# Nine-slot raw weight ring for the expert stream, with the MoE scratch buffers relocated to make room

A Trainium2 kernel in raw Bass, reviewed for correctness before it was run.

## The reference

~~~python
import math
import jax, jax.numpy as jnp
from jax import lax
import numpy as np
D_MODEL = 1024
BATCH = 1
SEQ = 512
DEPTH = 1
CHUNK = 64
Q_BLOCK = 128
ROPE_THETA = 500000.0
NORM_EPS = 1e-6
A_HEADS = 8
A_HEAD_DIM = 64
IDX_HEADS = 8
IDX_DIM = 64
TOPK_KEYS = 256
B_HEADS = 4
B_QK_DIM = 64
B_V_DIM = 2 * B_QK_DIM
ROT_DIM = A_HEAD_DIM // 4
N_EXPERTS = 32
TOP_EXPERTS = 4
D_EXPERT = 1024
SWIGLU_LIMIT = 7.0
SWIGLU_ALPHA = 1.702
MOE_BLOCK = 128
SPLITS = (A_HEADS * A_HEAD_DIM,
          A_HEAD_DIM,
          A_HEAD_DIM,
          IDX_HEADS * IDX_DIM,
          IDX_DIM,
          IDX_HEADS,
          B_HEADS * 2 * B_QK_DIM,
          B_HEADS * 2 * B_QK_DIM,
          B_HEADS * B_V_DIM)
D_IN = sum(SPLITS)
SPLIT_OFFSETS = np.cumsum(SPLITS)[:-1].tolist()
D_MIX = A_HEADS * A_HEAD_DIM + B_HEADS * B_V_DIM
kernel_name = 'hybrid_dsa_diffattn_moe_block'
def rms_norm(x, g):
    x32 = x.astype(jnp.float32)
    y = x32 * lax.rsqrt(jnp.mean(x32 * x32, axis=-1, keepdims=True) + NORM_EPS)
    return (y * g.astype(jnp.float32)).astype(x.dtype)
def rope_tables(positions):
    inv_freq = ROPE_THETA ** (-jnp.arange(0, ROT_DIM, 2, dtype=jnp.float32) / ROT_DIM)
    ang = positions.astype(jnp.float32)[..., None] * inv_freq
    return jnp.cos(ang), jnp.sin(ang)
def partial_rope(x, cos, sin):
    half = ROT_DIM // 2
    c = cos[:, :, None, :]
    s = sin[:, :, None, :]
    x1 = x[..., :half].astype(jnp.float32)
    x2 = x[..., half:ROT_DIM].astype(jnp.float32)
    rot = jnp.concatenate([x1 * c - x2 * s, x2 * c + x1 * s], axis=-1).astype(x.dtype)
    return jnp.concatenate([rot, x[..., ROT_DIM:]], axis=-1)
def to_blocks(t):
    b, s = t.shape[:2]
    return jnp.moveaxis(t.reshape(b, s // Q_BLOCK, Q_BLOCK, *t.shape[2:]), 1, 0)
def from_blocks(t):
    nb, b, qb = t.shape[:3]
    return jnp.moveaxis(t, 0, 1).reshape(b, nb * qb, *t.shape[3:])
def dsa_mixer(q, k, v, qi, ki, wi, k_sel):
    s_len = q.shape[1]
    key_chunk = jnp.arange(s_len) // CHUNK
    kv = jnp.concatenate([k, v], axis=-1)
    def block(args):
        bi, qb, qib, wib = args
        q_chunk = (bi * Q_BLOCK + jnp.arange(Q_BLOCK)) // CHUNK
        admissible = key_chunk[None, :] <= q_chunk[:, None]
        rel = jax.nn.relu(jnp.einsum('bqhd,bsd->bqhs', qib, ki).astype(jnp.float32))
        score = jnp.einsum('bqhs,bqh->bqs', rel, wib.astype(jnp.float32))
        score = jnp.where(admissible[None], score, -jnp.inf)
        _, idx = lax.top_k(score, k_sel)
        valid = key_chunk[idx] <= q_chunk[None, :, None]
        kv_sel = jax.vmap(lambda kvb, ib: kvb[ib])(kv, idx)
        k_sel_, v_sel = kv_sel[..., :A_HEAD_DIM], kv_sel[..., A_HEAD_DIM:]
        logits = jnp.einsum('bqhd,bqkd->bqhk', qb, k_sel_).astype(jnp.float32) * (A_HEAD_DIM ** -0.5)
        logits = jnp.where(valid[:, :, None, :], logits, -jnp.inf)
        p = jax.nn.softmax(logits, axis=-1).astype(v.dtype)
        return jnp.einsum('bqhk,bqkd->bqhd', p, v_sel)
    nb = s_len // Q_BLOCK
    out = lax.map(block, (jnp.arange(nb), to_blocks(q), to_blocks(qi), to_blocks(wi)))
    return from_blocks(out)
def diff_mixer(q1, q2, k1, k2, v, lam, lam_init, g_subln):
    s_len = q1.shape[1]
    key_chunk = jnp.arange(s_len) // CHUNK
    scale = B_QK_DIM ** -0.5
    def block(args):
        bi, q1b, q2b = args
        q_chunk = (bi * Q_BLOCK + jnp.arange(Q_BLOCK)) // CHUNK
        mask = (key_chunk[None, :] <= q_chunk[:, None])[None, None]
        s1 = jnp.einsum('bqhd,bshd->bhqs', q1b, k1).astype(jnp.float32) * scale
        s2 = jnp.einsum('bqhd,bshd->bhqs', q2b, k2).astype(jnp.float32) * scale
        p1 = jax.nn.softmax(jnp.where(mask, s1, -jnp.inf), axis=-1)
        p2 = jax.nn.softmax(jnp.where(mask, s2, -jnp.inf), axis=-1)
        a = (p1 - lam * p2).astype(v.dtype)
        return jnp.einsum('bhqs,bshd->bqhd', a, v)
    nb = s_len // Q_BLOCK
    o = from_blocks(lax.map(block, (jnp.arange(nb), to_blocks(q1), to_blocks(q2))))
    return rms_norm(o, g_subln) * (1.0 - lam_init)
def moe(h, w_router, b_router, w_gu, b_gu, w_down, b_down):
    b, s, d = h.shape
    n = b * s
    hf = h.reshape(n, d)
    logits = (hf @ w_router + b_router).astype(jnp.float32)
    top_vals, top_idx = lax.top_k(logits, TOP_EXPERTS)
    gates = jax.nn.softmax(top_vals, axis=-1)
    nk = n * TOP_EXPERTS
    flat_e = top_idx.reshape(-1)
    flat_tok = jnp.repeat(jnp.arange(n, dtype=jnp.int32), TOP_EXPERTS)
    flat_g = gates.reshape(-1)
    order = jnp.argsort(flat_e)
    e_sorted = flat_e[order]
    tok_sorted = flat_tok[order]
    g_sorted = flat_g[order]
    counts = jnp.bincount(flat_e, length=N_EXPERTS)
    padded = ((counts + MOE_BLOCK - 1) // MOE_BLOCK) * MOE_BLOCK
    start = jnp.cumsum(counts) - counts
    pend = jnp.cumsum(padded)
    pstart = pend - padded
    dest = pstart[e_sorted] + (jnp.arange(nk) - start[e_sorted])
    n_blocks = -(-(nk + N_EXPERTS * (MOE_BLOCK - 1)) // MOE_BLOCK)
    m = n_blocks * MOE_BLOCK
    slot_tok = jnp.full((m,), n, dtype=jnp.int32).at[dest].set(tok_sorted)
    slot_g = jnp.zeros((m,), jnp.float32).at[dest].set(g_sorted)
    block_expert = jnp.minimum(
        jnp.searchsorted(pend, jnp.arange(n_blocks) * MOE_BLOCK, side='right'), N_EXPERTS - 1)
    h_pad = jnp.concatenate([hf, jnp.zeros((1, d), hf.dtype)], axis=0)
    def expert_block(args):
        tok, g, e = args
        xb = h_pad[tok]
        gu = xb @ w_gu[e] + b_gu[e]
        glu = jnp.minimum(gu[:, :D_EXPERT], SWIGLU_LIMIT)
        lin = jnp.clip(gu[:, D_EXPERT:], -SWIGLU_LIMIT, SWIGLU_LIMIT)
        act = glu * jax.nn.sigmoid(SWIGLU_ALPHA * glu) * (lin + 1.0)
        return (act @ w_down[e] + b_down[e]) * g[:, None].astype(h.dtype)
    ys = lax.map(expert_block, (slot_tok.reshape(n_blocks, MOE_BLOCK),
                                slot_g.reshape(n_blocks, MOE_BLOCK), block_expert))
    out = jax.ops.segment_sum(ys.reshape(m, d), slot_tok, num_segments=n + 1)[:n]
    return out.reshape(b, s, d).astype(h.dtype)
def setup_inputs(seed: int = 0) -> dict:
    key = jax.random.key(seed)
    ks = jax.random.split(key, 24)
    f32 = jnp.float32
    L = DEPTH
    nrm = lambda k, shape, scale: jax.random.normal(k, shape, f32) * scale
    gain = lambda k, shape: 1.0 + 0.02 * jax.random.normal(k, shape, f32)
    x = jax.random.normal(ks[0], (BATCH, SEQ, D_MODEL), f32)
    offsets = jax.random.randint(ks[1], (BATCH, 1), 0, 4096) * CHUNK
    positions = (offsets + jnp.arange(SEQ)[None, :]).astype(jnp.int32)
    return {
        'x': x,
        'positions': positions,
        'g_attn': gain(ks[2], (L, D_MODEL)),
        'w_in': nrm(ks[3], (L, D_MODEL, D_IN), D_MODEL ** -0.5),
        'g_qa': gain(ks[4], (L, A_HEAD_DIM)),
        'g_ka': gain(ks[5], (L, A_HEAD_DIM)),
        'g_idx_k': gain(ks[6], (L, IDX_DIM)),
        'lambda_q1': nrm(ks[7], (L, B_QK_DIM), 0.1),
        'lambda_k1': nrm(ks[8], (L, B_QK_DIM), 0.1),
        'lambda_q2': nrm(ks[9], (L, B_QK_DIM), 0.1),
        'lambda_k2': nrm(ks[10], (L, B_QK_DIM), 0.1),
        'g_qb': gain(ks[11], (L, B_QK_DIM)),
        'g_kb': gain(ks[12], (L, B_QK_DIM)),
        'g_subln': gain(ks[13], (L, B_V_DIM)),
        'w_o': nrm(ks[14], (L, D_MIX, D_MODEL), D_MIX ** -0.5),
        'g_ffn': gain(ks[15], (L, D_MODEL)),
        'w_router': nrm(ks[16], (L, D_MODEL, N_EXPERTS), D_MODEL ** -0.5),
        'b_router': nrm(ks[17], (L, N_EXPERTS), 0.01),
        'w_gu': nrm(ks[18], (L, N_EXPERTS, D_MODEL, 2 * D_EXPERT), D_MODEL ** -0.5),
        'b_gu': nrm(ks[19], (L, N_EXPERTS, 2 * D_EXPERT), 0.02),
        'w_down': nrm(ks[20], (L, N_EXPERTS, D_EXPERT, D_MODEL), D_EXPERT ** -0.5),
        'b_down': nrm(ks[21], (L, N_EXPERTS, D_MODEL), 0.02),
    }
def reference(x, positions, g_attn, w_in, g_qa, g_ka, g_idx_k, lambda_q1, lambda_k1,
              lambda_q2, lambda_k2, g_qb, g_kb, g_subln, w_o, g_ffn, w_router, b_router,
              w_gu, b_gu, w_down, b_down):
    b, s, _ = x.shape
    k_sel = min(TOPK_KEYS, s // 4)
    cos, sin = rope_tables(positions)
    for layer in range(DEPTH):
        lam_init = 0.8 - 0.6 * math.exp(-0.3 * layer)
        h = rms_norm(x, g_attn[layer])
        proj = h @ w_in[layer]
        aq, ak, av, iq, ik, iw, bq, bk, bv = jnp.split(proj, SPLIT_OFFSETS, axis=-1)
        aq = partial_rope(rms_norm(aq.reshape(b, s, A_HEADS, A_HEAD_DIM), g_qa[layer]), cos, sin)
        ak = partial_rope(rms_norm(ak, g_ka[layer])[:, :, None], cos, sin)[:, :, 0]
        iq = partial_rope(iq.reshape(b, s, IDX_HEADS, IDX_DIM), cos, sin)
        ik = partial_rope(rms_norm(ik, g_idx_k[layer])[:, :, None], cos, sin)[:, :, 0]
        iw = iw * ((IDX_HEADS * IDX_DIM) ** -0.5)
        y_a = dsa_mixer(aq, ak, av, iq, ik, iw, k_sel).reshape(b, s, A_HEADS * A_HEAD_DIM)
        bq = bq.reshape(b, s, B_HEADS, 2, B_QK_DIM)
        bk = bk.reshape(b, s, B_HEADS, 2, B_QK_DIM)
        q1 = partial_rope(rms_norm(bq[:, :, :, 0], g_qb[layer]), cos, sin)
        q2 = partial_rope(rms_norm(bq[:, :, :, 1], g_qb[layer]), cos, sin)
        k1 = partial_rope(rms_norm(bk[:, :, :, 0], g_kb[layer]), cos, sin)
        k2 = partial_rope(rms_norm(bk[:, :, :, 1], g_kb[layer]), cos, sin)
        bv = bv.reshape(b, s, B_HEADS, B_V_DIM)
        lam = (jnp.exp(jnp.sum(lambda_q1[layer].astype(jnp.float32) * lambda_k1[layer].astype(jnp.float32)))
               - jnp.exp(jnp.sum(lambda_q2[layer].astype(jnp.float32) * lambda_k2[layer].astype(jnp.float32)))
               + lam_init)
        y_b = diff_mixer(q1, q2, k1, k2, bv, lam, lam_init, g_subln[layer]).reshape(b, s, B_HEADS * B_V_DIM)
        x = x + jnp.concatenate([y_a, y_b], axis=-1) @ w_o[layer]
        x = x + moe(rms_norm(x, g_ffn[layer]), w_router[layer], b_router[layer],
                    w_gu[layer], b_gu[layer], w_down[layer], b_down[layer])
    return x
_drawn_inputs = setup_inputs
def setup_inputs(seed=0):
    import zlib
    import numpy as np
    out = dict(_drawn_inputs(seed))
    spreads = {}
    factors = {'g_qa': 4.275,
     'g_ka': 6.712,
     'lambda_k2': 12.84,
     'b_gu': 5.723,
     'b_down': 6.583,
     'b_router': 3.193,
     'g_kb': 2.79}
    for name, (base, spread) in spreads.items():
        noise = np.random.default_rng([zlib.crc32(name.encode()), seed]).standard_normal(out[name].shape)
        drawn = base * np.exp(spread * noise) if base else spread * noise
        out[name] = __import__('jax').numpy.asarray(drawn.astype(out[name].dtype))
    for name, factor in factors.items():
        out[name] = (out[name] * factor).astype(out[name].dtype)
    return out
~~~

## The kernel before

This version passed the check below.

Parts that the change does not touch are left out, as marked.

~~~python
import math
from contextlib import ExitStack
import numpy as np
import concourse.bass as bass
from concourse import mybir
ALU = mybir.AluOpType
ACT = mybir.ActivationFunctionType
AX = mybir.AxisListType
F32 = mybir.dt.float32
F32R = mybir.dt.float32r
BF16 = mybir.dt.bfloat16
I32 = mybir.dt.int32
U32 = mybir.dt.uint32
P = 128
SEQ, D = 512, 1024
T = SEQ // P
KD = D // P
CHUNK = 64
ROPE_THETA = 500000.0
EPS = 1e-6
HA, HI, HB, HD = 8, 8, 4, 64
ROT = HD // 4
HALF = ROT // 2
TOPK = min(256, SEQ // 4)
E, TOPE, DE = 32, 4, 1024
LIMIT, ALPHA = 7.0, 1.702
LAM_INIT = 0.8 - 0.6 * math.exp(0.0)
FAR = 2 ** 14
INV_FREQ = np.array([ROPE_THETA ** (-j / ROT) for j in range(0, ROT, 2)]).astype(np.float32)
ROUND_BY = 1.5 * 2.0 ** 23
TWO_PI = (201 / 32, 253 / 128 * 2.0 ** -10, 2 * math.pi - 201 / 32 - 253 / 128 * 2.0 ** -10)
PI_BELOW = 3.1415925
MASKED = -1e30
TAKEN = -3e38
O_AQ, O_AK, O_AV, O_IQ = 0, 512, 576, 640
O_IK, O_IW, O_BQ, O_BK, O_BV = 1152, 1216, 1224, 1736, 2248
CHUNKS = [("iq", [(O_IQ, 512)]), ("kvi", [(O_IK, 72), (O_AK, 128)]), ("aq", [(O_AQ, 512)]),
          ("bq", [(O_BQ, 512)]), ("bk", [(O_BK, 512)]), ("bv", [(O_BV, 512)])]
CH = {c[0]: i for i, c in enumerate(CHUNKS)}
C_IW, C_AV = 64, 136
WO = len(CHUNKS)
WIDTH = [sum(n for _, n in c[1]) for c in CHUNKS] + [512, 512]
FIRST, REST = (2, 3), (0, 1)
ITEMS = [(0, t) for t in (2, 3, 1)] + [(c, t) for c in range(1, len(CHUNKS)) for t in range(T)]
ITEM_NO = {it: u for u, it in enumerate(ITEMS)}
ROUNDS_TOPK = TOPK // 8
PARTS = 4
ATTEND_AT = {14: 2, 15: 2, 16: 2, 17: 2, 18: 3, 19: 3, 20: 3, 21: 3, 22: 4}
# ... lines 49 to 58 left out
UNITS = 16 * T
NO = {unit(n): n for n in range(UNITS)}
def product_of(n):
    if not 0 <= n < UNITS:
        return None
    t, j = unit(n)
# ... lines 65 to 67 left out
LATE = {13: [("mix_a", 0)], 21: [("mix_a", 1)],
# ... lines 69 to 79 left out
def make_plan():
# ... lines 81 to 102 left out
    def lower():
        split = [st[1] for st in plan if st[0] == "w_lo"]
        ready = [st[1] for st in plan if st[0] == "w_hi" and st[1] not in split]
        if plan[-1][0] == "w_hi":
            ready = ready[:-1]
        plan.extend(("w_lo", m) for m in ready[:1])
    def attend(n):
# ... lines 110 to 132 left out
        for st in LATE.get(n, []):
# ... lines 134 to 136 left out
            if st == ("turn_y", T - 1, 0):
                plan.extend((kind, h) for h in range(2) for kind in ("bias_hi", "bias_lo"))
    attended = list(range(max(LATE) + 1))
    n_items = len(ITEMS)
    first_kv = ITEM_NO[(CH["kvi"], 0)]
    for s in range(n_items + 3):
# ... lines 143 to 148 left out
        def not_bk(name):
            return name not in ("bk", "bv")
        def only_bk(name):
            return name == "bk"
# ... lines 153 to 186 left out
PLAN = make_plan()
def number(kinds, count=lambda st: 1):
    at, out = 0, {}
    for st in PLAN:
        if st[0] in kinds:
            out[st] = at
            at += count(st)
    out["all"] = at
    return out
def turns_in(st):
    if st[0] == "turn_heads":
        name = CHUNKS[ITEMS[st[1]][0]][0]
        return {"iq": 2, "aq": 2, "bq": 2, "kvi": 1, "bk": 4}[name]
    return {"turn_h": 1, "turn_p": 1, "turn_y": 1, "turn_x1": 2, "route": 1}[st[0]]
TURN = number(("turn_h", "turn_heads", "turn_p", "turn_y", "turn_x1", "route"), turns_in)
SPLIT = number(("turn_h", "turn_y"), turns_in)
SCORE = number(("iscore", "score"))
PROD = number(("turn_p",))
COMBO = number(("combine",))
REL_PRODS = 2 * HA + HB
HEADED = [u for u in range(len(ITEMS)) if has_heads(u)]
NORMED = [u for u in HEADED if CHUNKS[ITEMS[u][0]][0] != "iq"]
N_TOPK_SCORES = HI * (T - 1)
NG, ND = KD, KD // 2
NCH = NG + ND
PER_ROUND = NCH * E
RAW, HL = 8, 4
LEAD = 2
GLU_TOP = LIMIT / (1.0 + math.exp(-ALPHA * LIMIT))
ROUNDS = SEQ // P
FIXED = 3
NARROW = sorted([4 * a + b for a in range(7) for b in (3, 4)] + [30])
WIDE = E - len(NARROW)
HALFP = P // 2
NOWHERE = 1.0e4
def narrow(j):
    return j in NARROW
def build(nc, x, positions, g_attn, w_in, g_qa, g_ka, g_idx_k, lambda_q1, lambda_k1,
          lambda_q2, lambda_k2, g_qb, g_kb, g_subln, w_o, g_ffn, w_router, b_router,
          w_gu, b_gu, w_down, b_down, out):
    with ExitStack() as ctx:
        at = {"free": 16512}
        def place(name, shape, dt, offset=None):
            size = int(np.prod(shape[1:])) * mybir.dt.size(dt)
            size = -(-size // 32) * 32
            if offset is None:
                offset = at["free"]
                at["free"] += size
            return nc.alloc_sbuf_tensor_at(name, shape, dt, offset=offset).ap()
        def sem(name):
            return ctx.enter_context(nc.semaphore(name))
        base = at["free"]
        W0 = place("W0", [P, 2, KD, 512], F32R)
        QA = place("QA", [P, HA, SEQ], F32R)
        W1 = place("W1", [P, 2, KD, 512], F32R)
        HT = place("HT", [P, 2, KD, SEQ], F32R)
        QB = place("QB", [P, 2 * HB, SEQ], F32R)
        KAI = place("KAI", [P, 2, 2, SEQ], F32R)
        stk = place("stk", [P, 2, 8, P], F32R)
        WR = place("WR", [P, 4, 1024], F32)
        VB = place("VB", [P, T, 512], F32)
        VA = place("VA", [P, T, HD], F32)
# ... lines 249 to 253 left out
        yA = place("yA", [P, 2, 512], F32)
        kept = at["free"]
        xs = place("xs", [P, T, D], F32, offset=base + 32768)
        squares = place("squares", [P, T, D], F32, offset=base + 49152)
        KB = W0
        IQ = QB
        Ew = raw
        PT = sq
        y = WR[:, 0, :]
        def yA_of(t):
            return yA[:, t, :] if t < 2 else y[:, 0:512]
        def yB_of(t):
            return y[:, 0:512] if t == 1 else y[:, 512:1024]
        def heads_yB(t):
            return yB_of(t).rearrange("p (h d) -> p h d", h=HB)
        def y_block(t, k):
            return yA_of(t)[:, k * P:(k + 1) * P] if k < 4 else yB_of(t)[:, (k - 4) * P:(k - 3) * P]
        xres = WR[:, 1, :]
        h2 = WR[:, 2, :]
        x1 = WR[:, 3, :]
        yT = stk
        x1T = xres.rearrange("p (k n) -> p k n", k=KD)
        GF = rel.rearrange("p a b -> p (a b)")
        whl = place("whl", [P, HL, 2, 2048], F32R, offset=base + 49152)
        o_qb = base + 49152 + 65536
        wraw = [place(f"wraw{s}", [P, 2048], F32, offset=base + 8192 * s if s < 6 else o_qb + 66560 + 8192 * (s - 6))
                for s in range(RAW)]
        bgs = place("bgs", [P, 3072], F32R, offset=o_qb)
        bg_raw = place("bg_raw", [P, 3072], F32, offset=o_qb + 12288)
        aT = place("aT", [P, 2, KD, P], F32R, offset=o_qb + 16384)
        xT = place("xT", [P, 2, KD, P], F32R, offset=o_qb + 24576)
        acts = place("acts", [P, 3, 1024], F32, offset=o_qb + 32768)
        xg1 = place("xg1", [P, D], F32, offset=o_qb + 45056)
        ysb = place("ysb", [P, D], F32, offset=o_qb + 50176)
        xg0 = place("xg0", [P, D], F32, offset=o_qb + 54272)
        xg = [xg0, xg1]
        oh = place("oh", [P, 2, T, P], BF16, offset=o_qb + 82944)
        rank = place("rank", [P, T, E + 1], F32, offset=o_qb + 63488)
        sel = [place(f"sel{n}", [P, P], F32R, offset=o_qb + (64032 if n else 62976)) for n in range(2)]
        gdup = place("gdup", [P, T, 3, E], F32, offset=o_qb + 64544)
        gT = place("gT", [3 * E, 2, T * P], F32R, offset=o_qb + 12288)
        fold_gu = place("fold_gu", [P, 2048], F32R, offset=o_qb + 32768)
        fold_y = place("fold_y", [P, D], F32R, offset=o_qb + 50176)
        spread = place("spread", [P, 2 * E], F32R, offset=o_qb + 49152)
        ids = place("ids", [P, E], I32, offset=o_qb + 49408)
        ordered = place("ordered", [P, E], F32, offset=o_qb + 49536)
        tie = place("tie", [P, E], F32, offset=o_qb + 49664)
        crow = place("crow", [P, E], F32, offset=o_qb + 49792)
        key = place("key", [P, E], F32, offset=o_qb + 49920)
        held = place("held", [P, E], F32, offset=o_qb + 50048)
        kcol = place("kcol", [P, 8], F32, offset=o_qb + 85152)
        left = place("left", [P, P], BF16, offset=o_qb + 85184)
        at["free"] = kept
        gden = place("gden", [P, T, E], F32, offset=o_qb + 62464)
        kef = gdup[:, :, 2, :]
        ident = place("ident", [P, P], F32)
        identb = place("identb", [P, P], BF16)
        causal = place("causal", [P, P], BF16)
        gcol = place("gcol", [P, KD], F32)
        gfcol = place("gfcol", [P, KD], F32)
        gh = place("gh", [P, 5, HD], F32)
        gsub = place("gsub", [P, 1], F32)
        posi = place("posi", [P, T], I32)
        posf = place("posf", [P, T], F32)
        ang = place("ang", [P, T, HALF], F32)
        cyc = place("cyc", [P, T, HALF], F32)
        cosr = place("cosr", [P, T, ROT], F32)
        sinr = place("sinr", [P, T, ROT], F32)
        gtab = place("gtab", [P, 2, 2, T, ROT], F32, offset=at["free"])
        selm = place("selm", [P, T, E], F32, offset=at["free"])
        one_t = place("one_t", [P, TOPE, E], F32, offset=at["free"] + 512)
        lamv = place("lamv", [P, 4, HD], F32, offset=at["free"])
        of_id = place("of_id", [P, P], F32R, offset=at["free"])
        of_count = place("of_count", [P, P], F32R, offset=at["free"] + 512)
        at["free"] += 1024
        lams = place("lams", [P, 8], F32)
        half = place("half", [P, 16], F32)
        ss = place("ss", [P, 5, 8], F32)
        rstd = place("rstd", [P, 5, 8], F32)
        rp = place("rp", [P, 2, 8, ROT], F32, offset=at["free"])
        iota_n = place("iota_n", [P, P], F32, offset=at["free"])
        fold = place("fold", [P, P], F32R, offset=at["free"] + 512)
        at["free"] += 1024
        xroot = place("xroot", [P, T], F32)
        iw = place("iw", [P, T, HI], F32)
# ... lines 339 to 341 left out
        ratio = place("ratio", [P, HB], F32)
        rl = place("rl", [P, 2, 8], F32)
        rlA = place("rlA", [P, HA], F32)
        tss = place("tss", [P, 4], F32)
        wrt = place("wrt", [P, KD, E], F32)
        brt = place("brt", [P, E], F32)
        lg = place("lg", [P, T, E], F32)
        selb = place("selb", [P, T, E], BF16)
        top8 = place("top8", [P, T, 8], F32)
        idx8 = place("idx8", [P, T, 8], U32)
        idxf = place("idxf", [P, T, TOPE], F32)
        gsum = place("gsum", [P, T], F32)
        iota = place("iota", [P, P], F32)
        tri = place("tri", [P, P], BF16)
        ones = place("ones", [P, P], BF16)
        tokf = place("tokf", [P, 1], F32)
        tokg = place("tokg", [P, T, E + 1, 5], BF16)
        idx = place("idx", [P, E], U32)
        gslot = place("gslot", [P, E + 1], F32)
        zero = place("zero", [P, 1], U32)
        passed = place("passed", [P, 2 * E], U32)
        ohd = place("ohd", [P, T, P], BF16, offset=o_qb + 58368)
        cmax = place("cmax", [P, 1], F32)
        cnt = place("cnt", [P, 1], I32)
        pick = place("pick", [P, E + 1], F32)
        assert at["free"] <= nc.sbuf_usable_end, at["free"]
        ps = ctx.enter_context(nc.psum_tensor("ps", [P, 8, 512], F32))
        S_BANK, TP_BANK, ACC, OB, OA = 0, 2, 4, 6, 7
        GU, DN, TP = 0, 4, 6
        hd = nc.dram_tensor("h_rows", (SEQ, D), F32).ap()
        x_in = [sem(f"x_in{t}") for t in range(T)]
        gcol_in = sem("gcol_in")
        gfcol_in = sem("gfcol_in")
        small_in = sem("small_in")
        pos_in = sem("pos_in")
        piece_in = [sem(f"piece_in{s}") for s in range(4)]
        xres_in = sem("xres_in")
        gf_in = sem("gf_in")
        const = sem("const")
        pool_step = sem("pool_step")
        dve_step = sem("dve_step")
        x_sum = sem("x_sum")
        x_mean = sem("x_mean")
# ... lines 385 to 446 left out
        bg_hi = sem("bg_hi")
        bg_ok = sem("bg_ok")
        landed = [sem(f"landed{s}") for s in range(RAW)]
        chunk_hi = sem("chunk_hi")
        chunk_lo = sem("chunk_lo")
        chunk_used = sem("chunk_used")
        slots_ok = sem("slots_ok")
# ... lines 454 to 492 left out
        SMALL = 16 * len(small)
# ... lines 494 to 504 left out
        def wait_wbuf(eng, m):
# ... lines 506 to 508 left out
            elif c == WO + 1:
                eng.wait_ge(projected, len(ITEMS))
            elif c >= 2:
                eng.wait_ge(projected, max(u for u in range(len(ITEMS)) if ITEMS[u][0] == c - 2) + 1)
        def piece(m):
            if m // 4 == WO:
# ... lines 515 to 517 left out
        def wait_piece(eng, m):
            eng.wait_ge(piece_in[m % 4], 16 * sum(len(CHUNKS[j // 4][1]) if j // 4 < WO else 1
                                                  for j in range(m % 4, m + 1, 4)))
        def heads_of(u):
# ... lines 522 to 541 left out
        def wait_stack(eng, u):
            k = HEADED.index(u)
            last = k - 1 if is_key(u) or (k and is_key(HEADED[k - 1])) else k - 2
            if last >= 0:
                st = ("turn_heads", HEADED[last])
# ... lines 547 to 599 left out
        def is0(r):
            return isinstance(r, int) and r == 0
        def after(eng, s, value):
            if not (isinstance(value, int) and value <= 0):
                eng.wait_ge(s, value)
        def chunk_no(e, c):
            if c < NG:
                return c if e == 0 else NCH * e - ND + c
# ... lines 608 to 614 left out
        def done(r, e, c):
            return PER_ROUND * r + chunk_no(e, c) + 1
        def chunk_src(e, c, at_=None):
            if at_ is None:
# ... lines 619 to 623 left out
            return ps[:, DN + j if j < 2 else TP + 1, 0:1]
        def gates_ps(j):
            return ps[:, DN + j if j < 2 else TP, 0:3]
        def a_of(e):
            return xT if e == E - 1 else aT
        def narrow_no(r, e):
            return len(NARROW) * r + NARROW.index(e)
        def blocks_of(b):
            return ps[:, TP + b, :].rearrange("p (k n) -> p k n", k=4)
        def high_of(tile, j, b):
            return tile[:, 0, 4 * b:4 * b + 4, 0:HALFP] if narrow(j) else tile[:, 0, 4 * b:4 * b + 4, :]
        def low_of(tile, j, b):
            return tile[:, 0, 4 * b:4 * b + 4, HALFP:P] if narrow(j) else tile[:, 1, 4 * b:4 * b + 4, :]
        def turned_ps(j, b):
            return blocks_of(b)[:, :, 0:HALFP] if narrow(j) else blocks_of(b)
        def dn_bank(e):
            return GU if e == E - 1 else DN
        found_ps = ps[:, TP, 0:5]
        def load_chunk(eng, r, e, c, at_=None):
            n = chunk_no(e, c)
            w = wraw[n % RAW]
            after(eng, chunk_lo, PER_ROUND * r + n - RAW + 1)
            eng.dma_start(w if c < NG else w.rearrange("p (j n) -> p j n", j=2),
                          chunk_src(e, c, at_)) \
               .then_inc(landed[n % RAW], 16)
        def split_hi(act, r, e, c):
            n = chunk_no(e, c)
            act.wait_ge(landed[n % RAW], 16 * (PER_ROUND // RAW * r + n // RAW + 1))
            after(act, chunk_used, PER_ROUND * r + n - HL + 1)
            act.activation(whl[:, n % HL, 0, :], wraw[n % RAW], ACT.Copy).then_inc(chunk_hi, 1)
        def split_lo(eng, r, e, c):
            n = chunk_no(e, c)
            eng.wait_ge(chunk_hi, done(r, e, c))
            eng.tensor_tensor(whl[:, n % HL, 1, :], wraw[n % RAW], whl[:, n % HL, 0, :].bitcast(F32),
                              ALU.subtract).then_inc(chunk_lo, 1)
        def most_of(eng):
            eng.wait_ge(counted, 1)
            return eng.value_load(cnt[0:1, 0:1], min_val=0, max_val=SEQ)
        def more_rounds(eng, one_round, most=None):
            if most is None:
                most = most_of(eng)
            with eng.If(most > P):
                with eng.Fori(1, ROUNDS) as r:
                    with eng.If(most > r * P):
                        one_round(r)
                    eng.nop()
        block = ctx.enter_context(nc.Block())
        @block.sync
        def _(sp):
# ... lines 673 to 701 left out
                    sp.wait_ge(score_ps, SCORE["all"])
                    for h in range(2):
                        sp.dma_start(bg_raw[E * h:E * h + E, 0:2 * DE], b_gu[0]).then_inc(bg_in, 16)
                        sp.dma_start(bg_raw[E * h:E * h + E, 2 * DE:3 * DE], b_down[0]).then_inc(bg_in, 16)
                sp.dma_start(xres, x[0, rows_of(t), :]).then_inc(xres_in, 16)
                if t == T - 1:
                    for c in range(6):
                        load_chunk(sp, 0, 0, c)
                sp.wait_ge(x1_ok, t + 1 if t < T - 1 else T + 1)
                sp.dma_start(out[0, rows_of(t), :], x1).then_inc(rows_out, 16)
                sp.wait_ge(h2_ok, t + 1)
                sp.dma_start(hd[rows_of(t), :], h2).then_inc(rows_out, 16)
            for c in range(6, NG):
                load_chunk(sp, 0, 0, c)
            def stream(r):
                ids_at = {}
                for e, c in chunks():
                    if c == 0 and e >= FIXED:
                        if is0(r) and e == FIXED:
                            sp.wait_ge(ids_ok, 1)
                        ids_at[e] = sp.value_load(ids[0:1, e:e + 1], min_val=0, max_val=E - 1)
                    if not is0(r) or chunk_no(e, c) >= RAW:
                        load_chunk(sp, r, e, c, ids_at.get(e))
            stream(0)
            more_rounds(sp, stream)
            sp.wait_ge(scattered, 16 * E)
        @block.gpsimd
        def _(pool):
            steps = [0]
            def link(ins):
                steps[0] += 1
                ins.then_inc(pool_step, 1)
                pool.wait_ge(pool_step, steps[0])
            link(pool.memset(ident, 0.0))
            link(pool.affine_select(out=ident, in_=ident, compare_op=ALU.not_equal, fill=1.0, base=0,
                                    pattern=[[-1, P]], channel_multiplier=1))
            link(pool.tensor_copy(identb, ident))
            link(pool.memset(half, -0.5))
            link(pool.memset(causal, 0.0))
            link(pool.memset(causal[0:CHUNK, CHUNK:P], MASKED))
            link(pool.iota(iota, pattern=[[1, P]], base=0, channel_multiplier=0,
                           allow_small_or_imprecise_dtypes=True))
            link(pool.memset(ones, 1.0))
            link(pool.affine_select(out=tri, in_=ones, compare_op=ALU.is_gt, fill=0.0, base=0,
                                    pattern=[[1, P]], channel_multiplier=-1))
            link(pool.iota(tokf, pattern=[[0, 1]], base=0, channel_multiplier=1,
                           allow_small_or_imprecise_dtypes=True))
            link(pool.memset(tokg, 0.0))
# ... lines 750 to 752 left out
            link(pool.memset(pick, 0.0))
            link(pool.affine_select(out=pick, in_=pick, compare_op=ALU.not_equal, fill=1.0, base=0,
                                    pattern=[[-1, E + 1]], channel_multiplier=1))
            link(pool.affine_select(out=pick, in_=pick, compare_op=ALU.not_equal, fill=1.0, base=-E,
                                    pattern=[[-1, E + 1]], channel_multiplier=1))
            link(pool.affine_select(out=pick, in_=pick, compare_op=ALU.not_equal, fill=1.0, base=-2 * E,
                                    pattern=[[-1, E + 1]], channel_multiplier=1))
            pool.memset(zero, 0).then_inc(const, 1)
            pool.wait_ge(x_mean, 1)
            pool.tensor_tensor(xroot, ss[:, 4, 0:T], half[:, 0:T], ALU.pow).then_inc(x_root, 1)
            for st in PLAN:
# ... lines 764 to 768 left out
                    pool.tensor_tensor(rstd[:, k % 4, 0:n], ss[:, k % 4, 0:n], half[:, 0:n],
                                       ALU.pow).then_inc(rooted, 1)
                elif st[0] == "mix_b":
                    pool.wait_ge(yss, st[1] + 1)
                    after(pool, y_scale, st[1])
                    pool.tensor_tensor(rstd[:, 4, 0:HB], ss[:, 4, 0:HB], half[:, 0:HB], ALU.pow) \
                        .then_inc(yroot, 1)
                elif st[0] == "biases":
                    pool.wait_ge(score_ps, SCORE["all"])
                    wait_turns(pool, through(("turn_y", T - 1, 1)))
                    pool.wait_ge(x1_root, T - 1)
                    pool.memset(bg_raw[2 * E:P, :], 0.0).then_inc(bg_zero, 1)
                    pool.wait_ge(bg_zero, 1)
                    link(pool.memset(fold[0:HALFP, :].bitcast(F32), 0.0))
                    link(pool.memset(iota_n, NOWHERE))
                    pool.iota(iota_n[:, 0:HALFP], pattern=[[1, HALFP]], base=0, channel_multiplier=0,
                              allow_small_or_imprecise_dtypes=True).then_inc(tables_ok, 1)
                elif st[0] == "post_mean":
                    pool.wait_ge(x1_mean, st[1] + 1)
                    pool.tensor_tensor(tss[:, 2:3], tss[:, 1:2], half[:, 0:1], ALU.pow).then_inc(x1_root, 1)
            pool.wait_ge(values_ok, values_no("A", T - 1, HA - 1))
            pool.memset(xg[0], 0.0).then_inc(xg_clear, 1)
            pool.wait_ge(xg_clear, 1)
            link(pool.iota(tie, pattern=[[-1, E]], base=E - 1, channel_multiplier=0,
                           allow_small_or_imprecise_dtypes=True))
            for f in range(FIXED):
                link(pool.memset(tie[:, f:f + 1], float(2 ** 16 * (FIXED - f))))
            link(pool.iota(ordered, pattern=[[1, E]], base=0, channel_multiplier=0,
                           allow_small_or_imprecise_dtypes=True))
            for j, n, first in ((3, 7, WIDE), (4, 7, WIDE + 1), (30, 1, E - 1), (5, 7, FIXED), (6, 6, FIXED + 1),
                                (31, 1, WIDE - 1)):
                link(pool.iota(ordered[:, j:j + 4 * n - 3:4], pattern=[[2, n]], base=first, channel_multiplier=0,
                               allow_small_or_imprecise_dtypes=True))
            link(pool.memset(spread.bitcast(F32), 0.0))
            link(pool.memset(left[:, HALFP:P], 0.0))
            pool.memset(left[:, 0:HALFP], 1.0).then_inc(tables_ok, 1)
            pool.wait_ge(rows_out, 32 * T)
            def gather(r, j):
                pool.wait_ge(idx_ok, E * r + j + 1)
                after(pool, xT_ps, 2 * E * r + 2 * max(j - 1, 0))
                if not is0(r):
                    pool.tensor_tensor(passed[:, j:j + 1], zero, zero, ALU.add).then_inc(passed_ok, 1)
                pool.indirect_dma_start(xg[j % 2], None, hd, bass.IndirectOffsetOnAxis(ap=idx[:, j:j + 1], axis=0),
                                        bounds_check=SEQ - 1, oob_is_err=False).then_inc(gathered[j % 2], 16)
            def scatter(r, e):
                pool.wait_ge(yrow_ok, E * r + e + 1)
                after(pool, scattered, 16 * (E * r + e))
                if not is0(r):
                    pool.tensor_tensor(passed[:, E + e:E + e + 1], zero, zero, ALU.add).then_inc(passed_ok, 1)
                pool.indirect_dma_start(out[0], bass.IndirectOffsetOnAxis(ap=idx[:, e:e + 1], axis=0),
                                        ysb, None, bounds_check=SEQ - 1, oob_is_err=False,
                                        compute_op=ALU.add).then_inc(scattered, 16)
            def pool_round(r):
# ... lines 822 to 827 left out
                for i in range(E + 2):
# ... lines 829 to 832 left out
                    if i + 2 < E:
                        gather(r, i + 2)
                if not is0(r):
                    pool.wait_ge(passed_ok, 2 * E * r)
                    pool.wait_ge(scattered, 16 * (E * r + E))
# ... lines 838 to 841 left out
        def _(act):
# ... lines 843 to 854 left out
            for st in PLAN:
# ... lines 856 to 927 left out
                elif kind == "exp":
# ... lines 929 to 938 left out
                    elif 24 <= n < 28:
                        act.wait_ge(heads_lo, len(HEADED))
                    elif unit(n - 4)[1] < 8 and n % 2:
                        act.wait_ge(combined, combo_no(product_of(n - 4)))
                    else:
                        pr = product_of(n - 4) or product_of(n - 3)
                        act.wait_ge(turned, TURN[("turn_p", pr)] + 1)
                    if t >= 2 and j == 0:
# ... lines 947 to 952 left out
                elif kind == "turn_p":
                    i, g, w = PROD[st], TURN[st], keys_of(st[1][1])
                    if REL_PRODS <= i < REL_PRODS + 2:
                        act.wait_ge(summed, len(NORMED))
                    act.wait_ge(turned, g + 1)
                    if i >= 2:
# ... lines 959 to 995 left out
                elif kind == "bias_hi":
                    cols = slice(st[1] * 3 * DE // 2, (st[1] + 1) * 3 * DE // 2)
                    act.wait_ge(bg_zero, 1)
                    act.wait_ge(bg_ok, 1)
                    act.activation(bgs[:, cols], bg_raw[:, cols], ACT.Copy).then_inc(bg_hi, 1)
                elif kind == "post_norm" and st[1] == T - 1:
# ... lines 1002 to 1015 left out
            def slots(r, j):
                after(act, gate_ps, E * r + j - 1)
                after(act, slots_ok, E * r + j)
                if is0(r) and j == FIXED:
                    act.wait_ge(rank_ok, 1)
                for t in range(T):
                    ins = act.activation(ohd[:, t, :], iota_n if narrow(j) else iota, ACT.Abs,
                                         bias=rank[:, t, j:j + 1], scale=-1.0)
                ins.then_inc(ohd_ok, 1)
                act.wait_ge(ohd_ok, (E - 2) * r + j - 1)
                act.activation(oh[:, j % 2], ohd, ACT.Relu, bias=1.0, scale=-1.0).then_inc(slots_ok, 1)
            def pick_gu(r, e):
                after(act, down_bias, E * r + e - 1)
                if e < FIXED:
                    act.activation(sel[e % 2], pick[:, e:e + 1].to_broadcast([P, P]), ACT.Copy).then_inc(pick_ok, 1)
# ... lines 1031 to 1047 left out
            def y_low_half(r, e):
                act.wait_ge(chunk_used, done(r, e, NCH - 1))
                after(act, scattered, 16 * (E * r + e))
                act.activation(fold_y.rearrange("p (a n) -> p a n", a=2), ps[:, DN:DN + 2, :],
                               ACT.Copy).then_inc(y_low, 1)
            def turn_g_hi():
                act.wait_ge(gT_ps, 1)
                act.activation(gT[:, 0, :], ps[0:3 * E, TP, :], ACT.Copy).then_inc(gT_hi, 1)
            def turn_x_hi(r, j):
                after(act, chunk_used, PER_ROUND * r if j == 0 else done(r, j - 1, NG - 1))
                for b in range(2):
                    act.wait_ge(xT_ps, 2 * E * r + 2 * j + b + 1)
                    act.activation(high_of(xT, j, b), turned_ps(j, b), ACT.Copy).then_inc(xT_hi, 1)
            def turn_a_hi(r, e):
                if e == E - 1:
                    act.wait_ge(chunk_used, done(r, e, NG - 1))
                else:
                    after(act, chunk_used, PER_ROUND * r if e == 0 else done(r, e - 1, NCH - 1))
                for b in range(2):
                    act.wait_ge(aT_ps, 2 * E * r + 2 * e + b + 1)
                    act.activation(high_of(a_of(e), e, b), turned_ps(e, b), ACT.Copy).then_inc(aT_hi, 1)
            def gated(r, e):
                if narrow(e):
                    act.wait_ge(gu_folded, narrow_no(r, e) + 1)
                else:
                    act.wait_ge(chunk_used, done(r, e, NG - 1))
                    after(act, act_ok, E * r + e)
                act.activation(acts[:, 0, :].rearrange("p (a n) -> p a n", a=2), ps[:, GU:GU + 2, :],
                               ACT.Gelu_apprx_sigmoid).then_inc(sig_ok, 1)
            def y_rows(r, e):
# ... lines 1078 to 1081 left out
                act.wait_ge(gslot_ok, E * r + e + 1)
                after(act, scattered, 16 * (E * r + e))
                act.activation(ysb.rearrange("p (a n) -> p a n", a=2), ps[:, dn_bank(e):dn_bank(e) + 2, :], ACT.Copy,
                               scale=gslot[:, e:e + 1]).then_inc(yrow_ok, 1)
            def act_round(r):
# ... lines 1087 to 1090 left out
                turn_x_hi(r, 0)
                for c in range(HL if is0(r) else 0, NG):
                    split_hi(act, r, 0, c)
                    if is0(r) and c == 4:
# ... lines 1095 to 1142 left out
        def _(dve):
# ... lines 1144 to 1148 left out
            for st in PLAN:
# ... lines 1150 to 1240 left out
                elif kind == "topk":
                    _, t, r = st
                    link(dve.max(top, work[t]))
                    link(dve.match_replace(work[t], top, work[t], TAKEN))
                elif kind == "mask":
                    t = st[1]
                    dve.tensor_scalar(maskA[t], work[t], TAKEN / 2, MASKED, ALU.is_gt, ALU.mult).then_inc(mask_ok, 1)
                elif kind == "score":
# ... lines 1249 to 1253 left out
                    dve.tensor_reduce(nmax[:, t % 2, j:j + 1], ps[:, S_BANK + v % 2, 0:keys_of(t)], AX.X,
                                      ALU.max, negate=True).then_inc(max_ok, 1)
                elif kind == "combine":
                    _, t, h = pr = st[1]
# ... lines 1258 to 1267 left out
                    if h == HB - 1:
                        after(dve, yb_ok, t - 1)
                        dve.reciprocal(rl[:, t % 2, :], lsum[:, t % 2, 0:2 * HB]).then_inc(rl_ok, 1)
                elif kind == "mix_b":
# ... lines 1272 to 1301 left out
                elif kind == "angles":
# ... lines 1303 to 1307 left out
                    for scale in (2.0 ** 15, 1.0):
                        link(dve.tensor_scalar(cyc, ang, 1.0 / (2 * math.pi * scale), ROUND_BY, ALU.mult, ALU.add))
                        link(dve.tensor_scalar(cyc, cyc, ROUND_BY, None, ALU.subtract))
                        for part in TWO_PI:
                            link(dve.scalar_tensor_tensor(out=ang, in0=cyc, scalar=-part * scale, in1=ang,
                                                          op0=ALU.mult, op1=ALU.add))
                    link(dve.tensor_scalar(ang, ang, PI_BELOW, -PI_BELOW, ALU.min, ALU.max))
                    link(dve.scalar_tensor_tensor(out=cyc, in0=ang, scalar=-1.0, in1=ang, op0=ALU.mult, op1=ALU.max))
                    dve.tensor_scalar(cyc, cyc, -1.0, math.pi / 2, ALU.mult, ALU.add).then_inc(angles, 1)
                elif kind == "setup":
# ... lines 1318 to 1341 left out
                elif kind == "bias_add":
                    dve.wait_ge(bg_in, 64)
                    dve.tensor_scalar(bg_raw[0:2 * E, DE:2 * DE], bg_raw[0:2 * E, DE:2 * DE], 1.0, None, ALU.add) \
                       .then_inc(bg_ok, 1)
                elif kind == "bias_lo":
                    cols = slice(st[1] * 3 * DE // 2, (st[1] + 1) * 3 * DE // 2)
                    dve.wait_ge(bg_hi, st[1] + 1)
                    dve.tensor_tensor(bgs[E:2 * E, cols], bg_raw[E:2 * E, cols], bgs[E:2 * E, cols].bitcast(F32),
                                      ALU.subtract).then_inc(bg_ok, 1)
                elif kind == "post":
                    t = st[1]
# ... lines 1353 to 1382 left out
                elif kind == "route":
# ... lines 1384 to 1388 left out
                    dve.wait_ge(turn_read[g % 2], g // 2 + 1)
                    link(dve.max(top8[:, t, :], lg[:, t, :]))
                    link(dve.max_index(idx8[:, t, :], top8[:, t, :], lg[:, t, :]))
                    link(dve.tensor_copy(idxf[:, t, :], idx8[:, t, 0:TOPE]))
# ... lines 1393 to 1455 left out
            def most_rows():
# ... lines 1457 to 1459 left out
                link(dve.tensor_tensor(key, key, held, ALU.mult))
                link(dve.tensor_reduce(cmax, key, AX.X, ALU.max))
                dve.tensor_copy(cnt, cmax).then_inc(counted, 1)
            def first_slots(r, j):
# ... lines 1464 to 1497 left out
            def lin(r, e):
# ... lines 1499 to 1502 left out
                dve.tensor_scalar(acts[:, 1, :].rearrange("p (a n) -> p a n", a=2), ps[:, GU + 2:GU + 4, :],
                                  LIMIT + 1.0, 1.0 - LIMIT, ALU.min, ALU.max).then_inc(lin_ok, 1)
            def activate(r, e):
                dve.wait_ge(sig_ok, E * r + e + 1)
# ... lines 1507 to 1575 left out
        def _(pe):
# ... lines 1577 to 1793 left out
            def chunk_products(r, e, c, a, banks):
                pe.wait_ge(chunk_lo, done(r, e, c))
                nj = len(a[0])
                w = whl[:, chunk_no(e, c) % HL].rearrange("p s (j n) -> p s j n", j=nj)
# ... lines 1798 to 1864 left out
            def pe_round(r):
# ... lines 1866 to 1874 left out
                if is0(r):
                    pe.wait_ge(bg_ok, 3)
                    keep_warm(20)
                pe.wait_ge(counts_read, 1)
# ... lines 1879 to 1895 left out
_INS = ['x', 'positions', 'g_attn', 'w_in', 'g_qa', 'g_ka', 'g_idx_k', 'lambda_q1', 'lambda_k1',
        'lambda_q2', 'lambda_k2', 'g_qb', 'g_kb', 'g_subln', 'w_o', 'g_ffn', 'w_router', 'b_router',
        'w_gu', 'b_gu', 'w_down', 'b_down']
_OUTS = [((1, SEQ, D), 'float32')]
def kernel(**inputs):
# ... lines 1901 to 1904 left out
    for name in _INS:
        a = np.ascontiguousarray(inputs[name])
        arrays[f"in_{name}_dram"] = a
        args.append(nc.dram_tensor(f"in_{name}_dram", a.shape, mybir.dt.from_np(a.dtype), kind="ExternalInput").ap())
    for i, (shape, dtype) in enumerate(_OUTS):
        dt = mybir.dt.from_np(np.dtype(dtype))
        args.append(nc.dram_tensor(f"out_{i}_dram", shape, dt, kind="ExternalOutput").ap())
# ... lines 1912 to 1915 left out
~~~

## The change

The change deepens the prefetch ring for raw expert weights from eight to nine 8 KiB slots, so that the weight DMAs can run one chunk further ahead of the hi/lo split. The ninth slot takes the 8 KiB that held `xg0`, `ohd` and an unused gap. `xg0` moves onto the finished bias staging area, `gT` onto the third plane of `acts`, and `ohd` onto the head gains, which are dead by then. The semaphore arithmetic is generalised because 384 chunks per round do not divide by nine, and Pool gets a wait so that it clears `xg0` only after the biases have been consumed.

~~~diff
--- before.py
+++ after.py
@@ -209,9 +209,9 @@
 N_TOPK_SCORES = HI * (T - 1)
 NG, ND = KD, KD // 2
 NCH = NG + ND
 PER_ROUND = NCH * E
-RAW, HL = 8, 4
+RAW, HL = 9, 4
 LEAD = 2
 GLU_TOP = LIMIT / (1.0 + math.exp(-ALPHA * LIMIT))
 ROUNDS = SEQ // P
 FIXED = 3
@@ -275,24 +275,24 @@
         x1T = xres.rearrange("p (k n) -> p k n", k=KD)
         GF = rel.rearrange("p a b -> p (a b)")
         whl = place("whl", [P, HL, 2, 2048], F32R, offset=base + 49152)
         o_qb = base + 49152 + 65536
-        wraw = [place(f"wraw{s}", [P, 2048], F32, offset=base + 8192 * s if s < 6 else o_qb + 66560 + 8192 * (s - 6))
-                for s in range(RAW)]
+        wraw_at = [base + 8192 * s for s in range(6)] + [o_qb + 66560, o_qb + 74752, o_qb + 54272]
+        wraw = [place(f"wraw{s}", [P, 2048], F32, offset=wraw_at[s]) for s in range(RAW)]
         bgs = place("bgs", [P, 3072], F32R, offset=o_qb)
         bg_raw = place("bg_raw", [P, 3072], F32, offset=o_qb + 12288)
         aT = place("aT", [P, 2, KD, P], F32R, offset=o_qb + 16384)
         xT = place("xT", [P, 2, KD, P], F32R, offset=o_qb + 24576)
         acts = place("acts", [P, 3, 1024], F32, offset=o_qb + 32768)
         xg1 = place("xg1", [P, D], F32, offset=o_qb + 45056)
         ysb = place("ysb", [P, D], F32, offset=o_qb + 50176)
-        xg0 = place("xg0", [P, D], F32, offset=o_qb + 54272)
+        xg0 = place("xg0", [P, D], F32, offset=o_qb + 12288)
         xg = [xg0, xg1]
         oh = place("oh", [P, 2, T, P], BF16, offset=o_qb + 82944)
         rank = place("rank", [P, T, E + 1], F32, offset=o_qb + 63488)
         sel = [place(f"sel{n}", [P, P], F32R, offset=o_qb + (64032 if n else 62976)) for n in range(2)]
         gdup = place("gdup", [P, T, 3, E], F32, offset=o_qb + 64544)
-        gT = place("gT", [3 * E, 2, T * P], F32R, offset=o_qb + 12288)
+        gT = place("gT", [3 * E, 2, T * P], F32R, offset=o_qb + 40960)
         fold_gu = place("fold_gu", [P, 2048], F32R, offset=o_qb + 32768)
         fold_y = place("fold_y", [P, D], F32R, offset=o_qb + 50176)
         spread = place("spread", [P, 2 * E], F32R, offset=o_qb + 49152)
         ids = place("ids", [P, E], I32, offset=o_qb + 49408)
@@ -310,8 +310,9 @@
         identb = place("identb", [P, P], BF16)
         causal = place("causal", [P, P], BF16)
         gcol = place("gcol", [P, KD], F32)
         gfcol = place("gfcol", [P, KD], F32)
+        ohd = place("ohd", [P, T, P], BF16, offset=at["free"])
         gh = place("gh", [P, 5, HD], F32)
         gsub = place("gsub", [P, 1], F32)
         posi = place("posi", [P, T], I32)
         posf = place("posf", [P, T], F32)
@@ -359,9 +360,8 @@
         idx = place("idx", [P, E], U32)
         gslot = place("gslot", [P, E + 1], F32)
         zero = place("zero", [P, 1], U32)
         passed = place("passed", [P, 2 * E], U32)
-        ohd = place("ohd", [P, T, P], BF16, offset=o_qb + 58368)
         cmax = place("cmax", [P, 1], F32)
         cnt = place("cnt", [P, 1], I32)
         pick = place("pick", [P, E + 1], F32)
         assert at["free"] <= nc.sbuf_usable_end, at["free"]
@@ -641,15 +641,16 @@
         found_ps = ps[:, TP, 0:5]
         def load_chunk(eng, r, e, c, at_=None):
             n = chunk_no(e, c)
             w = wraw[n % RAW]
-            after(eng, chunk_lo, PER_ROUND * r + n - RAW + 1)
+            after(eng, chunk_lo, PER_ROUND * r + max(n - RAW + 1, 0))
             eng.dma_start(w if c < NG else w.rearrange("p (j n) -> p j n", j=2),
                           chunk_src(e, c, at_)) \
                .then_inc(landed[n % RAW], 16)
         def split_hi(act, r, e, c):
             n = chunk_no(e, c)
-            act.wait_ge(landed[n % RAW], 16 * (PER_ROUND // RAW * r + n // RAW + 1))
+            per_slot = len(range(n % RAW, PER_ROUND, RAW))
+            act.wait_ge(landed[n % RAW], 16 * (per_slot * r + n // RAW + 1))
             after(act, chunk_used, PER_ROUND * r + n - HL + 1)
             act.activation(whl[:, n % HL, 0, :], wraw[n % RAW], ACT.Copy).then_inc(chunk_hi, 1)
         def split_lo(eng, r, e, c):
             n = chunk_no(e, c)
@@ -719,9 +720,9 @@
                     if c == 0 and e >= FIXED:
                         if is0(r) and e == FIXED:
                             sp.wait_ge(ids_ok, 1)
                         ids_at[e] = sp.value_load(ids[0:1, e:e + 1], min_val=0, max_val=E - 1)
-                    if not is0(r) or chunk_no(e, c) >= RAW:
+                    if not is0(r) or chunk_no(e, c) >= NG:
                         load_chunk(sp, r, e, c, ids_at.get(e))
             stream(0)
             more_rounds(sp, stream)
             sp.wait_ge(scattered, 16 * E)
@@ -786,8 +787,9 @@
                 elif st[0] == "post_mean":
                     pool.wait_ge(x1_mean, st[1] + 1)
                     pool.tensor_tensor(tss[:, 2:3], tss[:, 1:2], half[:, 0:1], ALU.pow).then_inc(x1_root, 1)
             pool.wait_ge(values_ok, values_no("A", T - 1, HA - 1))
+            pool.wait_ge(bg_ok, 4)
             pool.memset(xg[0], 0.0).then_inc(xg_clear, 1)
             pool.wait_ge(xg_clear, 1)
             link(pool.iota(tie, pattern=[[-1, E]], base=E - 1, channel_multiplier=0,
                            allow_small_or_imprecise_dtypes=True))
~~~

## The check

The check is the build for the chip, then a run in the instruction-level simulator with its race detector on. The run must end, and the outputs must be finite and agree with the reference within bounds. The ways it can end:

A. it passes
B. a data race: two accesses to the same memory (SBUF, PSUM or DRAM) that nothing orders, a PSUM bank conflict among them
C. a semaphore race: a wait that different increments can meet, or an increment or clear that is not ordered with a wait and can change what the wait sees
D. deadlock or hang: instructions wait on each other for ever, whether the build finds the cycle, the simulator stops, or the run times out
E. NaN or inf turns up in an output or on the way
F. wrong values: finite, but they differ from the reference by more than the check allows
G. a read of memory that was never written or still holds another tile's data, or an access out of bounds
H. the build refuses the kernel: no space, an operand or instruction that the hardware rules do not allow, or a check of the builder such as low-precision accumulation
I. the chip stops the program with an error

## The review, before the run

**Pool's new wait on `bg_ok` (least trusted).** `xg0` now sits at `o_qb + 12288`, on top of `bg_raw[:, 0:1024]`. `pool.memset(xg[0], 0.0)` must therefore be ordered after the accesses to `bg_raw`. The line added is `pool.wait_ge(bg_ok, 4)`.

The increments of `bg_ok` in view are all on DVE:
- `bias_add` gives one. It acts on the whole staging tile and adds 1.0, so it cannot run twice without spoiling the bias.
- `bias_lo` gives one per half. The plan appends it in `for h in range(2) for kind in ("bias_hi", "bias_lo")`, at the single step `("turn_y", T - 1, 0)`, so it gives two.

The total is 1 + 2 = 3. `bias_hi` increments `bg_hi`, the memset increments `bg_zero`, and the four bias DMAs increment `bg_in` (64). PE agrees with this count: `pe.wait_ge(bg_ok, 3)` is its wait before it goes on to use the finished `bgs`. A fourth increment would have to sit in omitted lines, and nothing in the bias path calls for one.

With a maximum of 3, Pool stops before clearing `xg[0]`. It then never issues `gather`, so `gathered` never rises and PE cannot transpose the rows. `xT_ps` stays at 0 and ACT blocks in `turn_x_hi`. `chunk_lo` stops, SP's weight stream fills its nine slots and blocks, and `scattered` never reaches `16 * E`. The correct value is 3: `bias_lo(1)` waits for `bg_hi` 2, so 3 covers every read of `bg_raw`.

**Ninth slot.** It spans `o_qb + 54272..62464`: the tail of `VB`, all of `VA`, and the 4 KiB after it, which is apparently the first half of `raw`/`Ew`. `gden` starts exactly at 62464. Chunk 8's first load has no `chunk_lo` wait, since `max(8 - 9 + 1, 0)` is 0. SP has however already passed `x1_ok` T+1 and `h2_ok` T. Those come after the attention products. Safe.

**Ring counts.** `PER_ROUND` is 12·32 = 384. Slots 0–5 receive 43 loads per round and slots 6–8 receive 42. `per_slot = len(range(n % RAW, PER_ROUND, RAW))` gives exactly these. Within a round, chunk n waits for `chunk_lo` n−8, which means chunk n−9 has been split. For n < 9 in a later round, the `max` makes the load wait for the whole previous round, which covers the last user of any slot. Safe.

**Initial loads.** Chunks 0–7 are issued explicitly. `stream(0)` now starts at `chunk_no >= NG`, so chunk 8 is loaded exactly once. Leaving `>= RAW` would have skipped it. Safe.

**`gT` on `acts[:, 2, :]` and `h2`.** The span is 40960..45056. The last DMA out of `h2` is ordered by `pool.wait_ge(rows_out, 32 * T)`, then gather, `xT_ps` and ACT's `turn_x_hi`, provided `turn_g_hi` follows that call. PE must also finish reading `gT` before DVE's `activate(0, 0)` writes the plane. Those lines are omitted, so a race is possible here. It would lie behind the stalled gather.

**`ohd` on `gh`.** It needs 4·128·2 = 1024 bytes and `gh` has 5·64·4 = 1280. The head gains are last used before attention ends, long before `slots`. Safe.

**`xg0` neighbours.** It ends at 16384, where `aT` begins, and `gT` has left that range. Safe.

**Numerics, dtypes, space.** No arithmetic changes. `ohd` no longer has its own fixed place in the old scratch and does not advance `at["free"]`, so the allocation total does not grow.

Chances: A 9%, B 5%, C 1%, D 80%, E 1%, F 2%, G 1%, H 1%, I 0%.

Forecast: D

## The result

The version deadlocked.

~~~text
DeadlockException: Deadlock detected!
simulate(): machine quiescent with 47 timeline(s) still parked — deadlock:
  core 0 I-14672: parked on SemWait { wait: SyncWait { sync_type: semaphore, id: 214, ant_name: Some("xT_hi"), wait_mode: sem_ge_imm, wait_value: Some(1), wait_reg: None }, receive_overhead_ns: 7 }
  core 0 I-14674: parked on DeviceAcquire { device: Engine { engine: DVE, component: WAIT_STAGE }, role: OTHER, parts: DeviceParts { mask: 65535, mode: 0 } }
  core 0 I-14676: parked on DeviceAcquire { device: Engine { engine: DVE, component: WAIT_STAGE }, role: OTHER, parts: DeviceParts { mask: 65535, mode: 0 } }
  core 0 I-14678: parked on DeviceAcquire { device: Engine { engine: DVE, component: WAIT_STAGE }, role: OTHER, parts: DeviceParts { mask: 65535, mode: 0 } }
  core 0 I-14680: parked on DeviceAcquire { device: Engine { engine: DVE, component: WAIT_STAGE }, role: OTHER, parts: DeviceParts { mask: 65535, mode: 0 } }
  core 0 I-14682: parked on DeviceAcquire { device: Engine { engine: DVE, component: WAIT_STAGE }, role: OTHER, parts: DeviceParts { mask: 65535, mode: 0 } }
  core 0 I-14684: parked on DeviceAcquire { device: Engine { engine: DVE, component: WAIT_STAGE }, role: OTHER, parts: DeviceParts { mask: 65535, mode: 0 } }
  core 0 I-14686: parked on DeviceAcquire { device: Engine { engine: DVE, component: WAIT_STAGE }, role: OTHER, parts: DeviceParts { mask: 65535, mode: 0 } }
  core 0 I-14688: parked on DeviceAcquire { device: Engine { engine: DVE, component: WAIT_STAGE }, role: OTHER, parts: DeviceParts { mask: 65535, mode: 0 } }
  core 0 I-14696: parked on DeviceAcquire { device: Engine { engine: DVE, component: ISSUE_QUEUE }, role: OTHER, parts: DeviceParts { mask: 65535, mode: 0 } }
  core 0 I-20603: parked on DeviceAcquire { device: Engine { engine: PE, component: WAIT_STAGE }, role: OTHER, parts: DeviceParts { mask: 65535, mode: 0 } }
  core 0 I-20603: parked on SemWait { wait: SyncWait { sync_type: semaphore, id: 211, ant_name: Some("gathered0"), wait_mode: sem_ge_imm, wait_value: Some(16), wait_reg: None }, receive_overhead_ns: 29 }
  core 0 I-20604: parked on DeviceAcquire { device: Engine { engine: PE, component: WAIT_STAGE }, role: OTHER, parts: DeviceParts { mask: 65535, mode: 0 } }
  core 0 I-20605: parked on DeviceAcquire { device: Engine { engine: PE, component: WAIT_STAGE }, role: OTHER, parts: DeviceParts { mask: 65535, mode: 0 } }
  core 0 I-20606: parked on DeviceAcquire { device: Engine { engine: PE, component: WAIT_STAGE }, role: OTHER, parts:
~~~

## The repair

A later version passed the same check. Against the failing version:

~~~diff
--- before.py
+++ after.py
@@ -782,19 +782,19 @@
                     pool.wait_ge(bg_zero, 1)
                     link(pool.memset(fold[0:HALFP, :].bitcast(F32), 0.0))
                     link(pool.memset(iota_n, NOWHERE))
                     pool.iota(iota_n[:, 0:HALFP], pattern=[[1, HALFP]], base=0, channel_multiplier=0,
                               allow_small_or_imprecise_dtypes=True).then_inc(tables_ok, 1)
                 elif st[0] == "post_mean":
                     pool.wait_ge(x1_mean, st[1] + 1)
                     pool.tensor_tensor(tss[:, 2:3], tss[:, 1:2], half[:, 0:1], ALU.pow).then_inc(x1_root, 1)
             pool.wait_ge(values_ok, values_no("A", T - 1, HA - 1))
-            pool.wait_ge(bg_ok, 4)
+            pool.wait_ge(bg_ok, 3)
             pool.memset(xg[0], 0.0).then_inc(xg_clear, 1)
             pool.wait_ge(xg_clear, 1)
             link(pool.iota(tie, pattern=[[-1, E]], base=E - 1, channel_multiplier=0,
                            allow_small_or_imprecise_dtypes=True))
             for f in range(FIXED):
                 link(pool.memset(tie[:, f:f + 1], float(2 ** 16 * (FIXED - f))))
             link(pool.iota(ordered, pattern=[[1, E]], base=0, channel_multiplier=0,
                            allow_small_or_imprecise_dtypes=True))
             for j, n, first in ((3, 7, WIDE), (4, 7, WIDE + 1), (30, 1, E - 1), (5, 7, FIXED), (6, 6, FIXED + 1),
~~~

## Why

The fault is one number on the Pool engine. The change moves `xg0` to `o_qb + 12288`, where `bg_raw` starts, and so adds a wait before Pool clears it:

`pool.wait_ge(bg_ok, 4)`

The printed increments of `bg_ok` add up to three. All are on DVE, in its pass over the plan:

- `bias_add` ends in `.then_inc(bg_ok, 1)`, for one. Its place in the plan is not printed, but a second pass would add 1.0 to the same columns again.
- `bias_lo` ends in `ALU.subtract).then_inc(bg_ok, 1)`. The plan extends with `for h in range(2) for kind in ("bias_hi", "bias_lo")` under `if st == ("turn_y", T - 1, 0):`, so it runs twice.

The other steps of the bias path raise other semaphores: `bg_in`, `bg_zero` and `bg_hi`. PE's existing `pe.wait_ge(bg_ok, 3)` agrees with the total of three.

In code order, Pool's wait stands after its loop over the plan. It precedes `pool.memset(xg[0], 0.0)`, the definition of `gather` and the expert rounds. No printed instruction holds `bg_ok` below three. The fourth increment is simply not among the printed lines.

Everything downstream then stops:

1. Pool never issues `gather`, so `.then_inc(gathered[j % 2], 16)` never runs.
2. PE stands at its wait for the first gathered rows. The tool shows `gathered0` with `wait_value: Some(16)`, which is one completed gather into `xg[0]`.
3. ACT's `turn_x_hi` needs `act.wait_ge(xT_ps, 2 * E * r + 2 * j + b + 1)`. With PE stopped, that cannot be met.
4. So `xT_hi` is never raised. The tool shows I-14672 parked on `xT_hi` with `wait_value: Some(1)`. The DVE entries listed after it, parked on `WAIT_STAGE` and `ISSUE_QUEUE`, are the queue filling up behind.

The two named semaphores are therefore symptoms. The printed tool text breaks off before all 47 timelines are listed, and the part shown contains no entry for `bg_ok`.

The repair changes only `4` to `3` on that line, and the resulting version passes. That is a cure, because three is the value that protects the memory. `bias_lo` for half `h` waits `dve.wait_ge(bg_hi, st[1] + 1)`, so `bg_ok` at 3 means both ACT copies and both DVE subtractions out of `bg_raw` are finished. `bias_add`, which rewrites part of `bg_raw`, is finished too. Pool may then overwrite `bg_raw[:, 0:1024]`. The wait was not removed, and the new overlap stays ordered.

The rest of the change is untouched by the repair and plays no part in the deadlock: the nine-slot ring, `per_slot`, the `max(n - RAW + 1, 0)`, the `>= NG` condition, and the new places of `gT` and `ohd`. The repaired version passed with all of it in place and the race detector on.

The evidence does not settle two points. Lines left out could hold a further `bg_ok` increment, but the two runs show that none arrives in time for this wait. What a version with the wait deleted would do is also open (not run).

## On a chip

The fault would hang a chip too, because a semaphore wait for a value that nothing supplies cannot be met by different timing. The Trainium skill, page "Debugging Trainium Hangs", lists unsatisfiable semaphore waits as a cause of kernel hangs, and a run that outlives the execution timeout is reported as a failure. No chip run is shown.

## The review in hindsight

The review was right, and the deciding step was to count increments instead of judging whether the new wait looked sensible. It wrote "The total is 1 + 2 = 3" from the printed increments and noted which semaphore each other printed step of the bias path raises. It then cross-checked the total against `pe.wait_ge(bg_ok, 3)`.

It also traced the consequence in the right order: `gather` never issued, `gathered` never raised, PE stopped, ACT stopped in `turn_x_hi`. The tool's two named waits, `gathered0` at 16 and `xT_hi` at 1, lie on that chain. It gave 3 as the correct value with the reason that it covers every read of `bg_raw`, and the repair uses exactly that.

One of its doubts, a possible race over `gT` on the third plane of `acts`, was marked as resting on omitted lines. The repaired version passed with that placement unchanged, so the doubt did not come true in that run. One detail was wrong: `bias_add` acts on `bg_raw[0:2 * E, DE:2 * DE]`, not on the whole staging tile. The argument that it cannot run twice without spoiling the bias still holds, so the forecast is not affected.

## What to carry to other kernels

When a change adds a wait on an existing semaphore, add up every increment over every trip and compare the total with the value waited for. Another engine's wait on the same semaphore is a quick cross-check. A wait value one above the total can show up as a deadlock on other semaphores further down the chain, so follow each parked wait back to whoever should have raised it. To repair such a wait, find the count that covers every earlier access to the reused memory, on every engine; here the repaired run kept the wait and lowered it to that count.
